# A change to a kernel

A Trainium2 kernel in raw Bass. Each change is traced through the code before it is run; then its result is given, and at the end why.

## The inputs

From the reference program:

~~~python
D_MODEL = 1024
BATCH = 1
SEQ = 128
DEPTH = 2
DEC_BATCH = 1
DEC_SEQ = 1024
PAST_LEN = 128
GRID_W = 64
MIX_W = D_MODEL
MLSTM_W = D_MODEL // 4
MLSTM_HEADS = 4
MLSTM_DH = MLSTM_W // MLSTM_HEADS
N_GATES = 4 * MLSTM_HEADS
CHUNK = 64
CONV_CH = D_MODEL // 4
CONV_WIDTH = 31
CONV_PAD = CONV_WIDTH // 2
MLA_W = D_MODEL // 2
MLA_HEADS = 8
MLA_V = MLA_W // MLA_HEADS
MLA_NOPE = 64
MLA_ROPE = 32
MLA_QK = MLA_NOPE + MLA_ROPE
Q_RANK = 256
KV_RANK = 128
Q_BLOCK = 128
ROPE_BASE = 10000.0
D_FF = (8 * D_MODEL + 3 * 256 - 1) // (3 * 256) * 256
EPS = 1e-6
IN_SIZES = (MLSTM_W, MLSTM_W, MLSTM_W, MLSTM_W, N_GATES, 2 * CONV_CH, Q_RANK, KV_RANK, MLA_ROPE)
IN_COLS = 4 * MLSTM_W + N_GATES + 2 * CONV_CH + Q_RANK + KV_RANK + MLA_ROPE
kernel_name = 'hybrid_mlstm_conv_mla_dit_step'
~~~

The reference program's inputs, by name, type and shape:

~~~text
x_prompt: float32 [1, 128, 1024]
x_sample: float32 [1, 1024, 1024]
cache_ckv: float32 [1, 2, 128, 128]
cache_krope: float32 [1, 2, 128, 32]
state_C: float32 [1, 2, 2, 4, 64, 64]
state_n: float32 [1, 2, 2, 4, 64]
state_m: float32 [1, 2, 2, 4]
c: float32 [1, 1024]
c_ctx: float32 [1024]
w_ada: float32 [2, 1024, 6144]
b_ada: float32 [2, 6144]
norm1_g: float32 [2, 1024]
w_in: float32 [2, 1024, 1968]
b_gates: float32 [2, 16]
mlstm_norm_g: float32 [2, 256]
conv_dw_w: float32 [2, 31, 256]
conv_dw_b: float32 [2, 256]
conv_ln_g: float32 [2, 256]
conv_ln_b: float32 [2, 256]
conv_pw_w: float32 [2, 256, 256]
mla_cq_g: float32 [2, 256]
mla_w_uq: float32 [2, 256, 768]
mla_ckv_g: float32 [2, 128]
mla_w_ukv: float32 [2, 128, 1024]
mla_qn_g: float32 [2, 96]
mla_kn_g: float32 [2, 96]
w_out: float32 [2, 1024, 1024]
norm2_g: float32 [2, 1024]
ffn_w_gu: float32 [2, 1024, 5632]
ffn_w_down: float32 [2, 2816, 1024]
~~~

## The kernel

This version passes the check below. Parts that the changes do not touch are left out, as marked.

~~~python
from contextlib import ExitStack
import concourse.bass as bass
import numpy as np
from concourse import mybir
F32 = mybir.dt.float32
F32R = mybir.dt.float32r
ACT = mybir.ActivationFunctionType
ALU = mybir.AluOpType
AX = mybir.AxisListType
P = 128
D_MODEL = 1024
SEQ = 128
DEC_SEQ = 1024
PAST = 128
DEPTH = 2
# ... lines 16 to 30 left out
EPS = 1e-6
NEG = -1e30
TOK = SEQ + DEC_SEQ
TILES = TOK // P
KC = D_MODEL // P
BLK = 384
NB = TOK // BLK
FC = D_FF // P
# ... lines 39 to 45 left out
V_BADA, V_N1, V_N2, V_MNG, V_DWB, V_LNG, V_LNB, V_CQG, V_CKVG, V_DW = 0, 48, 56, 64, 66, 68, 70, 72, 74, 75
# ... lines 47 to 52 left out
NVEC = V_KC + 1
# ... lines 54 to 58 left out
ADA_PE = 6
ADA_CUTS = (0, 7, 10)
LATE = 24
LAST = 48 - 16 - LATE
STRIDE = 4096
class Chain:
    def __init__(self, eng, sem, layer):
        self.eng, self.sem, self.base, self.n = eng, sem, layer * STRIDE, 0
    def inc(self, ins):
        self.n += 1
        ins.then_inc(self.sem, 1)
    def settle(self, back=0):
        self.eng.wait_ge(self.sem, self.base + (self.n - back))
# ... lines 72 to 74 left out
    def enter(self, i, size):
        self.outer, self.size = (self.base, self.n), size
        self.base, self.n = self.base + self.n + i * size, 0
    def leave(self, count):
        self.settle()
        if self.size > self.n:
            self.eng.sem_inc(self.sem, self.size - self.n)
        self.base, self.n = self.outer[0], self.outer[1] + count * self.size
    def end_layer(self):
        self.settle()
        assert self.n <= STRIDE, self.n
        if STRIDE > self.n:
            self.eng.sem_inc(self.sem, STRIDE - self.n)
class Signal:
    def __init__(self, sem, per_layer, first=0):
# ... lines 90 to 96 stand in the diff
        def sb(name, shape, dt=F32, where=ctx):
            return where.enter_context(nc.sbuf_tensor(name, shape, dt))
        cst = sb("cst", [P, C_ROPE])
# ... lines 100 to 106 stand in the diff
        krt = sb("krt", [P, KTILES, ROPE])
        normed = diag[0:32 * NB, :, :].rearrange("p t n -> p (t n)").rearrange("p (i n) -> p i n", n=BLK)
        mrow = sb("mrow", [DH, 4, TILES])
        wx = ExitStack()
        wada_p = sb("wada_p", [P, ADA_PE, KC, P], F32, wx)
        wada_v = sb("wada_v", [P, 16 - ADA_PE, D_MODEL], F32, wx)
# ... lines 113 to 128 left out
        wada_l = sb("wada_l", [P, 4, KC, P], F32, lx2)
# ... lines 130 to 146 left out
        wada_z = sb("wada_z", [P, 4, TOK], F32, zx)
# ... lines 148 to 151 left out
        z2 = sb("z2", [P, 4, TOK], F32, rest)
# ... lines 153 to 155 left out
        w_raw = sb("w_raw", [P, 2, KC * P], F32, s2)
        w_hi = sb("w_hi", [P, 2, KC * P], F32R, s2)
        w_lo = sb("w_lo", [P, 2, KC * P], F32R, s2)
# ... lines 159 to 166 stand in the diff
        reset = sb("reset", [DH, TOK], F32, s4r)
        ra = sb("ra", [P, TOK], F32, s4r)
# ... lines 169 to 176 left out
        crow = sb("crow", [P, 2, D_MODEL], F32, cx)
# ... lines 178 to 213 left out
        s8 = ExitStack()
# ... lines 215 to 217 left out
        g_hi = sb("g_hi", [P, 2, TOK], F32R, s8)
        g_lo = sb("g_lo", [P, 2, TOK], F32R, s8)
        d_hi = sb("d_hi", [P, 2, D_MODEL], F32R, s8)
# ... lines 221 to 227 stand in the diff
            return ps[:, b:b + n, 0:BLK]
        def blocks(ap):
            return ap.rearrange("p (b n) -> p b n", n=BLK)
        def spread(ap, n):
            return ap.unsqueeze(len(ap.shape)).to_broadcast([*ap.shape, n])
        def sig(name, per, first=0):
            return Signal(ctx.enter_context(nc.semaphore(name)), per, first)
        NG = FC // 2
        const_in = sig("const_in", 0)
        cond_ok = sig("cond_ok", 0)
        vec_in = sig("vec_in", 16)
        crow_in = sig("crow_in", 16)
        crow_ok = sig("crow_ok", 1)
        ada1_in = sig("ada1_in", 16)
        ada1_vin = [sig(f"ada1_vin{i}", 16) for i in range(2)]
        ada1_used = sig("ada1_used", 1)
        ada2_in = [sig(f"ada2_in{i}", LATE // 4 * 16) for i in range(4)]
        ada2_used = sig("ada2_used", LATE)
        ada3_in = [sig(f"ada3_in{i}", LAST // 4 * 16) for i in range(4)]
        ada3_used = sig("ada3_used", LAST)
        mod_ok = sig("mod_ok", 1)
        sq_ok = sig("sq_ok", 2 * KC)
        sq_used = sig("sq_used", 2 * KC)
        rs_var = sig("rs_var", 4)
# ... lines 252 to 254 left out
        rs_rows = sig("rs_rows", 2)
# ... lines 256 to 259 left out
        w_in_ = [sig(f"w_in{i}", 12 * 16) for i in range(2)]
        w_hi_ok = sig("w_hi_ok", 24)
        w_lo_ok = sig("w_lo_ok", 24)
        w_used = sig("w_used", 24)
        z_free_a = sig("z_free_a", 14)
        z_free_d = sig("z_free_d", 10)
# ... lines 266 to 357 left out
        f_gu = sig("f_gu", 6 * NG, first=1)
        f_silu = sig("f_silu", 6 * NG)
        f_act = sig("f_act", 6 * NG, first=1)
# ... lines 361 to 366 stand in the diff
        A = nc.scalar.activation
        V = nc.vector
        MM = nc.tensor.matmul
# ... lines 370 to 380 left out
        def _(sp):
            sp.dma_start(cst[:, :], const[:, 0:C_ROPE]).then_inc(const_in.sem, 16)
# ... lines 383 to 398 stand in the diff
                def ada2(first, last):
# ... lines 400 to 419 stand in the diff
                sp.dma_start(cst_st[:, 1], c0[bass.ds(l, 1)].rearrange("a p d j n -> (a p) d j n")).then_inc(ml_c0.sem, 16)
                sp.wait_ge(cq_ok.sem, cq_ok.at(l, 2))
                sp.dma_start(o_ckv[bass.ds(l, 1)].rearrange("a p n -> (a p) n"), zc(Z_CKV)[:, 0:SEQ]).then_inc(ckv_out.sem, 16)
# ... lines 423 to 426 left out
                sp.dma_start(o_c[bass.ds(l, 1)].rearrange("a p d j n -> (a p) d j n"), cst_st[:, 0]).then_inc(st_out.sem, 16)
                sp.dma_start(o_m[bass.ds(l, 1), 0].rearrange("a p n -> (a p) n"), rb[DH:DH + 4, SEQ - 1:SEQ]).then_inc(st_out.sem, 16)
# ... lines 429 to 438 stand in the diff
                sp.dma_start(krt[:, TILES, :], ctx_kr[bass.ds(l, 1)].rearrange("a p n -> (a p) n")).then_inc(at_in.sem, 16)
                sp.dma_start(rope_in[:, :, :, :], const[:, C_ROPE:NCONST].rearrange("p (w t n) -> p w t n", w=2, n=ROPE)).then_inc(at_in.sem, 16)
                for h in range(2):
                    sp.dma_start(hw[:, h], whd[bass.ds(l, 1), h].rearrange("a p n -> (a p) n")).then_inc(hw_in[h].sem, 16)
# ... lines 443 to 449 left out
                for n in range(16, 24):
                    if n >= 18:
                        sp.wait_ge(w_hi_ok.sem, w_hi_ok.at(l, n - 1))
                        sp.wait_ge(w_lo_ok.sem, w_lo_ok.at(l, n - 1))
                    sp.dma_start(w_raw[:, n % 2], wout[bass.ds(l, 1), n - 16].rearrange("a p n -> (a p) n")) \
                        .then_inc(w_in_[n % 2].sem, 16)
# ... lines 456 to 462 left out
                    sp.dma_start(f_raw[:, slot], src).then_inc(f_in[slot].sem, 16)
                def gu_src(f, part):
# ... lines 465 to 470 stand in the diff
                    for n in range(4):
                        ff(n % 2, f_hi_ok.at(l, g * 6 + (6 + n - 1)),
                           wgu[bass.ds(l, 1), bass.ds(g * 2 + (2 + n // 2), 1), :, n % 2].rearrange("a b p n -> (a b p) n"))
                for n in range(2):
                    ff(n, f_hi_ok.at(l, 6 * (NG - 1) + 4 + n - 1), wdn[bass.ds(l, 1), 2 * (NG - 1) + n].rearrange("a p n -> (a p) n"))
            sp.wait_ge(f_res.sem, f_res.at(DEPTH, 0))
            sp.dma_start(yout, x[:, :, :]).then_inc(y_out.sem, 16)
            sp.wait_ge(y_out.sem, 16)
            sp.wait_ge(ckv_out.sem, ckv_out.at(DEPTH, 0))
            sp.wait_ge(st_out.sem, st_out.at(DEPTH, 0))
            sp.wait_ge(spilled.sem, spilled.at(DEPTH, 0))
        @block.tensor
        def _(pe):
            for s in (f_dn, at_pv, f_gu):
                pe.sem_inc(s.sem, s.first)
# ... lines 486 to 496 stand in the diff
                    pe.wait_ge(rs_inv.sem, rs_inv.at(l, which + 1))
                    for b in range(NB):
                        mm = MM(ps[:, b, 0:BLK], ones[32 * b:32 * b + 1, :], normed[32 * b:32 * b + 1, 2, :], start=True, stop=True)
                    mm.then_inc(rs_row.sem, 1)
                def halves_ok(which, k):
                    s = alo_ok[k % 2]
                    pe.wait_ge(s.sem, s.at(l, which * KC // 2 + k // 2 + 1))
# ... lines 504 to 510 left out
                def chunk3(n):
                    pe.wait_ge(w_lo_ok.sem, w_lo_ok.at(l, n + 1))
                    if n in (3, 5):
                        pe.wait_ge(z_free_d.sem, z_free_d.at(l, n // 2))
                    elif n >= 18:
                        pe.wait_ge(z_free_d.sem, z_free_d.at(l, n - 15))
# ... lines 517 to 524 left out
                    sums(0, c)
                def modulation(bank, c, weights):
# ... lines 527 to 536 stand in the diff
                for k in range(KC):
                    halves_ok(0, k)
# ... lines 539 to 638 left out
                for b in range(NB):
                    for c in range(2):
# ... lines 641 to 647 stand in the diff
                for c in range(2):
                    for t in range(TILES):
                        mm = MM(ps[:, 4, t:t + 1], cvsq[:, c, t * P:(t + 1) * P], ones[:, 0:1],
# ... lines 651 to 773 left out
                for u in range(UNITS):
# ... lines 775 to 781 stand in the diff
                        head(i * 2 + e, e, LATER, True, i + 1)
# ... lines 783 to 791 left out
                pe.wait_ge(z_free_d.sem, z_free_d.at(l, 10))
                rows(1)
                pe.wait_ge(rs_rows.sem, rs_rows.at(l, 2))
# ... lines 795 to 825 left out
                def group(g, v0):
                    for v in range(v0, 6):
                        unit(v, g)
                    unit(0, g + 1)
                    down(g)
# ... lines 831 to 845 left out
        def _(act):
            act.wait_ge(const_in.sem, 48)
# ... lines 848 to 868 stand in the diff
                            ins = A(a_hi[:, c, :], nt[:, 1, :], ACT.Copy)
                        else:
                            for s, part in REQUESTS:
                                ins = A(a_hi[:, c, part], nt[:, 0, part], ACT.Identity, bias=mod[:, 24 * which + c, s:s + 1])
                        ins.then_inc(ahi_ok.sem, 1)
                def w_high(n):
                    act.wait_ge(w_in_[n % 2].sem, w_in_[0].at(l, 16 * (n // 2 + 1)))
# ... lines 876 to 890 stand in the diff
                    if n < 4:
                        if n % 2 == 0:
                            act.wait_ge(w_used.sem, w_used.at(l, n + 1))
                            if n:
                                act.wait_ge(z_free_d.sem, z_free_d.at(l, 1))
                            A(blocks(sigb[:, :]), src, ACT.Sigmoid).then_inc(z_free_a.sem, 1)
                    else:
# ... lines 898 to 904 stand in the diff
                    if n + 2 < 16:
                        w_high(n + 2)
                    if n == 13:
# ... lines 908 to 914 left out
                        A(lf[:, :], ra[0:DH, :], ACT.Ln, bias=ones[0:DH, 0:1]).then_inc(ml_ln.sem, 1)
                act.wait_ge(w_used.sem, w_used.at(l, 16))
                act.wait_ge(z_free_a.sem, z_free_a.at(l, 14))
                A(lsq_b[:, :, :], z2[:, 0:2, :], ACT.Square).then_inc(c_sq.sem, 1)
                A(lsq_a[:, :], z2[:, 2, :], ACT.Square).then_inc(c_sq.sem, 1)
# ... lines 920 to 956 left out
                for c in range(2):
                    aa = A(csq[:, c, :], csq[:, c, :], ACT.Silu, bias=vecs[:, V_LNB + c:V_LNB + c + 1],
                           scale=vecs[:, V_LNG + c:V_LNG + c + 1])
# ... lines 960 to 1040 left out
                with act.Fori(0, H // 2 - 1) as i:
# ... lines 1042 to 1045 left out
                    own.leave(H // 2 - 1)
                head(H - 2, 0, H // 2 - 1, LATER, True, False)
# ... lines 1048 to 1053 stand in the diff
                    square(1, n - 16)
                act.wait_ge(w_used.sem, w_used.at(l, 24))
                def f_high(slot, count, dst, used_sem, used):
                    act.wait_ge(f_in[slot].sem, f_in[0].at(l, count))
                    if used_sem is not None:
                        act.wait_ge(used_sem.sem, used)
                    A(dst, f_raw[:, slot], ACT.Copy).then_inc(f_hi_ok.sem, 1)
                def silu(v, g):
# ... lines 1062 to 1064 left out
                    A(sg[:, v % 2, :], ps[:, 2 * (v % 2), 0:BLK], ACT.Silu).then_inc(f_silu.sem, 1)
                for n in range(2):
                    f_high(n, 16, gu_hi[:, 0, n], None, None)
                norm(1)
# ... lines 1069 to 1074 stand in the diff
                        f_high(n, 32 + g * 48 + 16, d_hi[:, n], f_dn, f_dn.at(l, g * 24))
                    silu(1, g)
                    silu(2, g)
                    for n in range(2):
                        f_high(n, 32 + g * 48 + 32, gu_hi[:, 0, n], f_gu, f_gu.at(l, g * 6 + 3))
                    for v in range(3, 6):
                        silu(v, g)
                    for n in range(2):
                        f_high(n, 32 + g * 48 + 48, gu_hi[:, 1, n], f_gu, f_gu.at(l, g * 6 + 6))
                    silu(0, g + 1)
# ... lines 1085 to 1093 left out
        def _(dve):
            for s in (f_res, at_y, f_act):
                dve.sem_inc(s.sem, s.first)
            dve.wait_ge(const_in.sem, 48)
# ... lines 1098 to 1103 stand in the diff
                    for s in range(2):
                        if own.n > 1:
# ... lines 1106 to 1113 stand in the diff
                        ins = TS(small[:, TILES * i:TILES * (i + 1)], sums, 1.0 / width, EPS, ALU.mult, ALU.add)
                    ins.then_inc(rs_var.sem, 1)
# ... lines 1116 to 1118 left out
                def diagonals(dst=diag, at=0):
                    return TT(dst[:, :, :], ident.unsqueeze(1).to_broadcast([P, TILES, P]), spread(small[:, 40 + at:40 + at + TILES], P), ALU.mult)
                row = flat[:, 0:TOK]
# ... lines 1122 to 1143 stand in the diff
                            s = alo_ok[c % 2]
                            dve.wait_ge(s.sem, s.at(l, which * KC // 2 + c // 2))
                        for s, part in REQUESTS:
# ... lines 1147 to 1153 left out
                    for c in range(0, KC, 2):
                        normalised(c + 1)
                        dve.wait_ge(ahi_ok.sem, ahi_ok.at(l, which * KC + c + 1))
# ... lines 1157 to 1162 left out
                dve.wait_ge(f_res.sem, f_res.at(l, 0))
# ... lines 1164 to 1167 left out
                def late_modulation(first, last):
                    for m in range(first, last):
                        dve.wait_ge(ada2_in[m % 4].sem, ada2_in[m % 4].at(l, 16 * (m // 4 + 1)))
# ... lines 1171 to 1178 stand in the diff
                    TT(u[:, c, CONV_PAD:CONV_PAD + SEQ], ps[:, b0, 0:SEQ], sigb[:, 0:SEQ], ALU.mult)
# ... lines 1180 to 1187 stand in the diff
                        tap = vecs[:, V_DW + c * CONV_WIDTH + k:V_DW + c * CONV_WIDTH + k + 1]
                        if k == 0:
                            own.inc(TS(yc[:, c, 0:Y_LEN], u[:, c, 0:Y_LEN], tap, vecs[:, V_DWB + c:V_DWB + c + 1], ALU.mult, ALU.add))
# ... lines 1191 to 1193 left out
                        else:
                            own.settle()
# ... lines 1196 to 1201 stand in the diff
                V.memset(mrow[:, 0:2, :], 0.0)
                link(V.memset(rr[:, :], 0.0))
# ... lines 1204 to 1263 left out
                for i in range(TILES):
# ... lines 1265 to 1275 left out
                    for d, t in enumerate(tiles):
                        dve.wait_ge(ml_pv.sem, ml_pv.at(l, 2 * i + d + 1))
                        ds = slice(4 * d, 4 * d + 4)
# ... lines 1279 to 1368 left out
                def low_rows(h, e):
                    dve.wait_ge(at_mhi.sem, at_mhi.at(l, h + 1))
                    TT(ql[e][QK:QK + 1, :], flat[QK:QK + 1, 0:TOK], qh[e][QK:QK + 1, :].bitcast(F32), ALU.subtract).then_inc(at_mlo.sem, 1)
                def output(h, e, o):
# ... lines 1373 to 1378 left out
                    TT(ya[half, (e + o) % 2, 0:n], ps[0:DH, bank, 0:n], rec[0:DH, 0:n], ALU.mult).then_inc(at_y.sem, 1)
# ... lines 1380 to 1392 left out
                pointwise_low(0)
                split(0, 0)
# ... lines 1395 to 1403 stand in the diff
                    for e in range(2):
                        head(i * 2 + e, e, True, True)
# ... lines 1406 to 1409 left out
                def f_low(slot, count, dst, hi):
                    dve.wait_ge(f_hi_ok.sem, f_hi_ok.at(l, count))
                    TT(dst, f_raw[:, slot], hi.bitcast(F32), ALU.subtract).then_inc(f_lo_ok.sem, 1)
# ... lines 1413 to 1416 left out
                def residual(dst, bank0, gate, sem):
                    STT(dst[:, 0:SEQ], ps[:, bank0, 0:SEQ], gate[:, 0:1], dst[:, 0:SEQ], ALU.mult, ALU.add)
                    STT(dst[:, SEQ:BLK], ps[:, bank0, SEQ:BLK], gate[:, 1:2], dst[:, SEQ:BLK], ALU.mult, ALU.add)
                    STT(blocks(dst[:, BLK:TOK]), banks(bank0 + 1, 2), gate[:, 1:2], blocks(dst[:, BLK:TOK]),
                        ALU.mult, ALU.add).then_inc(sem, 1)
                for n in range(16, 24):
                    dve.wait_ge(w_used.sem, w_used.at(l, n + 1))
                    residual(x[:, n - 16, :], 3 * (n % 2), mod[:, n, :], z_free_d.sem)
                dve.wait_ge(z_free_d.sem, z_free_d.at(l, 10))
# ... lines 1426 to 1428 left out
                def product(v, g):
# ... lines 1430 to 1433 left out
                    TT(g_lo[:, f, b], at[:, v % 2, :], g_hi[:, f, b].bitcast(F32), ALU.subtract).then_inc(f_act.sem, 1)
                def fold(g):
                    for o in range(KC):
                        gate = mod[:, 40 + o, :]
                        for b in range(NB):
# ... lines 1439 to 1447 left out
                            ins.then_inc(f_res.sem, 1)
                for n in range(2, 4):
                    gu_low(n)
# ... lines 1451 to 1474 stand in the diff
                    product(v, NG - 1)
                fold(NG - 1)
                dve.wait_ge(f_res.sem, f_res.at(l + 1, 0))
                own.end_layer()
        @block.gpsimd
        def _(pool):
            pool.sem_inc(at_done.sem, at_done.first)
            G = nc.gpsimd
            for l in range(DEPTH):
                own = Chain(pool, pool_own, l)
                link = own.link
                def w_low(n):
# ... lines 1487 to 1500 stand in the diff
                    for d, t in enumerate((i, (TILES - i) % TILES)):
                        if i:
                            pool.wait_ge(ml_pv.sem, ml_pv.at(l, 2 * (i - 1) + d + 1))
                        G.tensor_tensor(kw[:, d], kt[:, t, :].rearrange("p (h d) -> p h d", h=HEADS_M),
                                        spread(cols[:, 1, t, 4 * d:4 * d + 4], DH), ALU.mult).then_inc(ml_kw.sem, 1)
                pool.wait_ge(at_in.sem, at_in.at(l, 48))
                for t0, tl, vg in ((0, TILES, V_QN), (TILES, KTILES, V_KN)):
# ... lines 1508 to 1511 left out
                    for b in range(2):
                        ins = G.tensor_tensor(pairs[0][:, :, :, b, :], pairs[1][:, :, :, b, :],
                                              gp[:, :, 1 - b, :].unsqueeze(1).to_broadcast([P, tl, 2, 8]), ALU.mult)
                ins.then_inc(at_tab.sem, 1)
                def first(h):
# ... lines 1517 to 1522 left out
                    for b in range(2):
                        ins = G.tensor_tensor(s_[:, :, :, b, :], x_[:, :, :, 1 - b, :], sines[:, :, :, b, :], ALU.mult)
                    link(ins)
                    G.tensor_tensor(plain, by_cos, by_sin, ALU.add).then_inc(at_rope.sem, 1)
                def low(h, e, i0, o):
# ... lines 1528 to 1531 left out
                    G.tensor_tensor(a_lo[half, chunk, q0:q0 + n], ya[half, (e + o) % 2, 0:n].unsqueeze(1),
                                    a_hi[half, chunk, q0:q0 + n].bitcast(F32), ALU.subtract).then_inc(at_done.sem, 1)
                def head(h, e, i0, i2):
# ... lines 1535 to 1540 left out
                    if isinstance(h, int) and h == H - 1:
# ... lines 1542 to 1544 left out
                        pool.wait_ge(w_lo_ok.sem, w_lo_ok.at(l, 18))
# ... lines 1546 to 1556 left out
                head(H - 1, 1, H // 2 - 1, False)
                pool.wait_ge(at_done.sem, at_done.at(l, 3 * H))
# ... lines 1559 to 1564 stand in the diff
    cst[:, C_ID:C_ID + P] = np.eye(P)
# ... lines 1566 to 1591 left out
def kernel(**inputs):
# ... lines 1593 to 1596 left out
    L = DEPTH
    def fm(a):
        return a.T.reshape(-1, P, a.shape[0]).transpose(1, 0, 2)
    arr = {}
# ... lines 1601 to 1603 left out
    vec = np.zeros((L, P, NVEC), f32)
# ... lines 1605 to 1612 left out
    for part, col in gates.items():
# ... lines 1614 to 1618 left out
    for at, name in ((V_QC, "mla_qn_g"), (V_KC, "mla_kn_g")):
        vec[:, 0:NOPE, at], vec[:, NOPE:, at] = g[name][:, 0:NOPE], 1.0
    arr["vec"] = vec
    arr["const"], arr["mconst"] = constants()
    def tiles(w):
# ... lines 1624 to 1631 stand in the diff
        misc[:, :, part:part + 4] = w[:, :, 1024 + col:1028 + col]
# ... lines 1633 to 1636 left out
    arr["win"] = tiles(np.concatenate(cols, 2)).reshape(L, 16, P, KC * P)
    arr["wout"] = tiles(g["w_out"]).reshape(L, KC, P, KC * P)
# ... lines 1639 to 1649 left out
    arr = {k: np.ascontiguousarray(v) for k, v in arr.items()}
# ... lines 1651 to 1661 left out
    return tuple(np.ascontiguousarray(v) for v in (
        y[None, :SEQ], y[None, SEQ:], ckv, kr, cn[None, ..., :DH], cn[None, ..., DH], r["o_m"].reshape(1, L, 2, HEADS_M)))
~~~

## The check

Each version is built for the chip and then run in the instruction-level simulator with its race detector on. The run must end, and the outputs must be finite and agree with the reference within bounds. A version can fail by a data race, a semaphore race, a deadlock, NaN or inf, wrong values, a read of memory that it has not written, or a refusal by the build. The simulator fills memory that was never written with NaN and refuses most reads of bytes that still belong to an earlier tile.

## Change 1, to the kernel above

~~~diff
--- before.py
+++ after.py
@@ -90,7 +90,7 @@
         self.sem, self.per, self.first = sem, per_layer, first
     def at(self, layer, k):
         return layer * self.per + (k + self.first)
-def build(nc, xin, cvec, crow_d, vec, const, mconst, wada_a, wada_b, win, wout, wgu, wdn, pww, whd, ctx_ckv, ctx_kr,
+def build(nc, xin, cvec, crow_d, vec, const, mconst, wada_a, wada_b, wada_c, win, wout, wgu, wdn, pww, whd, ctx_ckv, ctx_kr,
           c0, yout, o_ckv, o_kr, o_c, o_m, spill):
     ctx = ExitStack()
     with ctx:
@@ -100,7 +100,7 @@
         ident, ones, eps = cst[:, C_ID:C_ID + P], cst[:, C_ONE:C_ONE + P], cst[:, C_EPS:C_EPS + 1]
         vecs = sb("vecs", [P, NVEC])
         cond = sb("cond", [P, KC, 2])
-        mod = sb("mod", [P, 48, 2])
+        mods = sb("mods", [P, DEPTH, 48, 2])
         gain = sb("gain", [P, 2, KC, 2])
         small = sb("small", [P, 64])
         diag = sb("diag", [P, TILES, P])
@@ -159,8 +159,6 @@
         mc = sb("mc", [P, M_RESET], F32, s2)
         sb("s2_at", [P, 2 * KC * P - M_RESET], F32, s2)
         s1 = ExitStack()
-        nsq = sb("nsq", [P, 2, TOK], F32, s1)
-        nt = sb("nt", [P, 2, TOK], F32, s1)
         inv_rows = sb("inv_rows", [P, TOK], F32, s1)
         s1.close()
         s4r = ExitStack()
@@ -221,7 +219,16 @@
         d_lo = sb("d_lo", [P, 2, D_MODEL], F32R, s8)
         sg = sb("sg", [P, 2, BLK], F32, s8)
         at = sb("at", [P, 2, BLK], F32, s8)
+        crow_f = sb("crow_f", [P, 2, D_MODEL], F32, s8)
+        dots = sb("dots", [P, D_MODEL], mybir.dt.bfloat16, s8)
+        wada_f = diag[:, 0:KC, :].rearrange("p t n -> p (t n)")
         s8.close()
+        s9 = ExitStack()
+        sb("s9_at", [P, 14848], F32, s9)
+        n2sq = sb("n2sq", [P, 2, TOK], F32, s9)
+        n2t = sb("n2t", [P, 2, TOK], F32, s9)
+        s9.close()
+        norm_sq, halves = (z2[:, 0:2, :], n2sq), (z2[:, 2:4, :], n2t)
         ps = ctx.enter_context(nc.psum_tensor("ps", [P, 8, 512], F32))
         flat = ps[:, :, :].rearrange("p b n -> p (b n)")
         def banks(b, n=NB):
@@ -361,6 +368,10 @@
         f_dn = sig("f_dn", 24 * NG, first=1)
         f_res = sig("f_res", 24 * NG, first=1)
         y_out = sig("y_out", 0)
+        crow_f_in = sig("crow_f_in", 0)
+        crow_f_ok = sig("crow_f_ok", 0)
+        next_in = sig("next_in", 0)
+        next_used = sig("next_used", 0)
         act_own = ctx.enter_context(nc.semaphore("act_own"))
         dve_own = ctx.enter_context(nc.semaphore("dve_own"))
         pool_own = ctx.enter_context(nc.semaphore("pool_own"))
@@ -383,16 +394,21 @@
             sp.dma_start(cond[:, :, :], cvec).then_inc(const_in.sem, 16)
             sp.dma_start(x[:, :, :], xin).then_inc(const_in.sem, 16)
             for l in range(DEPTH):
+                def load_w_in(n):
+                    sp.dma_start(w_raw[:, n % 2], win[bass.ds(l, 1), n].rearrange("a p n -> (a p) n")) \
+                        .then_inc(w_in_[n % 2].sem, 16)
                 sp.wait_ge(f_gu.sem, f_gu.at(l, 0))
-                sp.dma_start(vecs[:, :], vec[bass.ds(l, 1)].rearrange("a p n -> (a p) n")).then_inc(vec_in.sem, 16)
-                for p in range(2):
-                    part = slice(ADA_CUTS[p], ADA_CUTS[p + 1])
-                    sp.dma_start(wada_v[:, part], wada_b[bass.ds(l, 1), :, part]
-                                 .rearrange("a p c n -> (a p) c n")).then_inc(ada1_vin[p].sem, 16)
-                    if p == 0:
-                        sp.wait_ge(f_res.sem, f_res.at(l, 0))
-                        sp.dma_start(crow[:, :, :], crow_d).then_inc(crow_in.sem, 16)
-                        sp.dma_start(wada_p[:, :, :, :], wada_a[bass.ds(l, 1), :, 0:ADA_PE].rearrange("a p c k n -> (a p) c k n")).then_inc(ada1_in.sem, 16)
+                if l == 0:
+                    sp.dma_start(vecs[:, :], vec[bass.ds(l, 1)].rearrange("a p n -> (a p) n")).then_inc(vec_in.sem, 16)
+                    for p in range(2):
+                        part = slice(ADA_CUTS[p], ADA_CUTS[p + 1])
+                        sp.dma_start(wada_v[:, part], wada_b[:, part]).then_inc(ada1_vin[p].sem, 16)
+                        if p == 0:
+                            sp.dma_start(crow[:, :, :], crow_d).then_inc(crow_in.sem, 16)
+                            sp.dma_start(wada_p[:, :, :, :], wada_a[:, 0:ADA_PE]).then_inc(ada1_in.sem, 16)
+                for n in range(2):
+                    load_w_in(n)
+                sp.wait_ge(f_res.sem, f_res.at(l, 0))
                 sp.wait_ge(const_in.sem, 48)
                 sp.dma_start(spill, x[:, :, :]).then_inc(spilled.sem, 32)
                 sp.dma_start(mc[:, :], mconst[:, 0:M_RESET]).then_inc(ml_in.sem, 16)
@@ -400,20 +416,18 @@
                     for m in range(first, last):
                         if m >= 4:
                             sp.wait_ge(ada2_used.sem, ada2_used.at(l, m - 3))
-                        sp.dma_start(wada_z[:, m % 4, 0:D_MODEL], wada_b[bass.ds(l, 1), :, 16 - ADA_PE + m].rearrange("a p n -> (a p) n")) \
+                        sp.dma_start(wada_z[:, m % 4, 0:D_MODEL], wada_b[:, 16 - ADA_PE + m]) \
                             .then_inc(ada2_in[m % 4].sem, 16)
-                for n in range(16):
-                    if n >= 2:
-                        sp.wait_ge(w_hi_ok.sem, w_hi_ok.at(l, n - 1))
-                        sp.wait_ge(w_lo_ok.sem, w_lo_ok.at(l, n - 1))
-                    sp.dma_start(w_raw[:, n % 2], win[bass.ds(l, 1), n].rearrange("a p n -> (a p) n")) \
-                        .then_inc(w_in_[n % 2].sem, 16)
+                ahead = {3: (0, 4), 5: (4, 9), 7: (9, 13), 8: (13, 17), 9: (17, 21), 10: (21, LATE)}
+                for n in range(2, 16):
+                    sp.wait_ge(w_hi_ok.sem, w_hi_ok.at(l, n - 1))
+                    sp.wait_ge(w_lo_ok.sem, w_lo_ok.at(l, n - 1))
+                    load_w_in(n)
                     if n == 3:
                         sp.wait_ge(nh_ok.sem, nh_ok.at(l, KC))
                         sp.wait_ge(spilled.sem, spilled.at(l, 32))
-                    if 3 <= n < 9:
-                        cuts = (0, 8, 12, 16, 20, 22, LATE)
-                        ada2(cuts[n - 3], cuts[n - 2])
+                    if l == 0 and n in ahead:
+                        ada2(*ahead[n])
                 sp.wait_ge(cv_y.sem, cv_y.at(l, 1))
                 sp.dma_start(reset[:, :], mconst[0:DH, M_RESET:NMC]).then_inc(ml_reset.sem, 16)
                 sp.wait_ge(w_used.sem, w_used.at(l, 16))
@@ -429,10 +443,10 @@
                 sp.dma_start(o_m[bass.ds(l, 1), 1].rearrange("a p n -> (a p) n"), rb[DH + 32:DH + 36, 0:1]).then_inc(st_out.sem, 16)
                 sp.wait_ge(ml_out.sem, ml_out.at(l, 2 * TILES))
                 sp.dma_start(pw[:, :, :, :], pww[bass.ds(l, 1)].rearrange("a p k o n -> (a p) k o n")).then_inc(pw_in.sem, 16)
-                for m in range(LAST):
+                for m in range(LAST if l == 0 else 0):
                     if m >= 4:
                         sp.wait_ge(ada3_used.sem, ada3_used.at(l, m - 3))
-                    sp.dma_start(wada_l[:, m % 4], wada_a[bass.ds(l, 1), :, ADA_PE + m].rearrange("a p k n -> (a p) k n")).then_inc(ada3_in[m % 4].sem, 16)
+                    sp.dma_start(wada_l[:, m % 4], wada_a[:, ADA_PE + m]).then_inc(ada3_in[m % 4].sem, 16)
                 sp.wait_ge(ml_done.sem, ml_done.at(l, 1))
                 sp.wait_ge(st_out.sem, st_out.at(l, 48))
                 sp.dma_start(ctxk[:, :], ctx_ckv[bass.ds(l, 1)].rearrange("a p n -> (a p) n")).then_inc(at_in.sem, 16)
@@ -465,6 +479,10 @@
                     return wgu[bass.ds(l, 1), f, :, part].rearrange("a p n -> (a p) n")
                 for n in range(4):
                     ff(n % 2, f_hi_ok.at(l, n - 1) if n >= 2 else None, gu_src(n // 2, n % 2))
+                if l + 1 < DEPTH:
+                    sp.wait_ge(z_free_d.sem, z_free_d.at(l, 10))
+                    sp.dma_start(vecs[:, :], vec[l + 1]).then_inc(vec_in.sem, 16)
+                    sp.dma_start(crow_f[:, :, :], crow_d).then_inc(crow_f_in.sem, 16)
                 with sp.Fori(0, NG - 1) as g:
                     for n in range(2):
                         ff(n, f_hi_ok.at(l, g * 6 + (4 + n - 1)), wdn[bass.ds(l, 1), bass.ds(g * 2 + n, 1)].rearrange("a b p n -> (a b p) n"))
@@ -486,11 +504,10 @@
             pe.wait_ge(const_in.sem, 48)
             pe.wait_ge(cond_ok.sem, 1)
             for l in range(DEPTH):
-                pe.wait_ge(f_res.sem, f_res.at(l, 0))
                 def sums(which, c):
                     pe.wait_ge(sq_ok.sem, sq_ok.at(l, which * KC + c + 1))
                     for b in range(NB):
-                        mm = MM(ps[32 * b:32 * b + 32, 6, 0:BLK], ones[:, 0:32], nsq[:, c % 2, b * BLK:(b + 1) * BLK],
+                        mm = MM(ps[32 * b:32 * b + 32, 6 * which, 0:BLK], ones[:, 0:32], norm_sq[which][:, c % 2, b * BLK:(b + 1) * BLK],
                                 start=(c == 0), stop=(c == KC - 1))
                     mm.then_inc(sq_used.sem, 1)
                 def rows(which):
@@ -527,10 +544,11 @@
                     for k in range(KC):
                         mm = MM(ps[:, bank, 2 * c:2 * c + 2], weights[:, k, :], cond[:, k, :], start=(k == 0), stop=(k == KC - 1))
                     return mm
-                pe.wait_ge(ada1_in.sem, ada1_in.at(l, 16))
-                for c in range(ADA_PE):
-                    mm = modulation(7, c, wada_p[:, c])
-                mm.then_inc(ada1_used.sem, 1)
+                if l == 0:
+                    pe.wait_ge(ada1_in.sem, ada1_in.at(l, 16))
+                    for c in range(ADA_PE):
+                        mm = modulation(7, c, wada_p[:, c])
+                    mm.then_inc(ada1_used.sem, 1)
                 rows(0)
                 pe.wait_ge(rs_rows.sem, rs_rows.at(l, 1))
                 pe.wait_ge(w_lo_ok.sem, w_lo_ok.at(l, 2))
@@ -641,7 +659,7 @@
                         mm = MM(ps[:, 5 + b, 0:BLK], ones, csq[:, c, b * BLK:(b + 1) * BLK], start=(c == 0), stop=(c == 1))
                 mm.then_inc(cv_sum.sem, 1)
                 def last_modulation(first, last):
-                    for m in range(first, last):
+                    for m in range(first, last) if l == 0 else ():
                         pe.wait_ge(ada3_in[m % 4].sem, ada3_in[m % 4].at(l, 16 * (m // 4 + 1)))
                         modulation(3, m, wada_l[:, m % 4]).then_inc(ada3_used.sem, 1)
                 pe.wait_ge(cv_sq.sem, cv_sq.at(l, 1))
@@ -775,7 +793,8 @@
                     max_unit(0, 0, u, True)
                 max_rows(0)
                 pe.wait_ge(cv_done.sem, cv_done.at(l, 2))
-                pe.wait_ge(mod_ok.sem, mod_ok.at(l, 1))
+                if l == 0:
+                    pe.wait_ge(mod_ok.sem, mod_ok.at(l, 1))
                 head(0, 0, FIRST, True, 1)
                 with pe.Fori(0, H // 2 - 1) as i:
                     for e in range(2):
@@ -848,21 +867,25 @@
             A(cond[:, :, :], cond[:, :, :], ACT.Silu).then_inc(cond_ok.sem, 1)
             for l in range(DEPTH):
                 own = Chain(act, act_own, l)
+                mod = mods[:, l]
                 def root(n, k):
                     act.wait_ge(rs_var.sem, rs_var.at(l, k))
                     A(small[:, 20:20 + n], small[:, 0:n], ACT.Sqrt).then_inc(rs_root.sem, 1)
                 def square(which, c):
                     if which:
                         act.wait_ge(z_free_d.sem, z_free_d.at(l, 2 + c + 1))
+                    else:
+                        act.wait_ge(f_res.sem, f_res.at(l, 3 * (c + 1) - 24 if l else 0))
                     if c >= 2:
                         act.wait_ge(sq_used.sem, sq_used.at(l, which * KC + c - 1))
-                    A(nsq[:, c % 2, :], x[:, c, :], ACT.Square).then_inc(sq_ok.sem, 1)
+                    A(norm_sq[which][:, c % 2, :], x[:, c, :], ACT.Square).then_inc(sq_ok.sem, 1)
                 def norm(which):
                     act.wait_ge(rs_var.sem, rs_var.at(l, (1, 4)[which]))
                     A(normed[:, 1, :], normed[:, 0, :], ACT.Sqrt).then_inc(rs_root.sem, 1)
                     act.wait_ge(rs_row.sem, rs_row.at(l, which + 1))
                     A(blocks(inv_rows[:, :]), banks(0), ACT.Copy).then_inc(rs_rows.sem, 1)
                 def highs(which):
+                    nt = halves[which]
                     for c in range(KC):
                         act.wait_ge(nh_ok.sem, nh_ok.at(l, which * KC + c + 1))
                         if c % 2:
@@ -876,15 +899,19 @@
                     if n >= 2:
                         act.wait_ge(w_used.sem, w_used.at(l, n - 1))
                     A(w_hi[:, n % 2, :], w_raw[:, n % 2, :], ACT.Copy).then_inc(w_hi_ok.sem, 1)
-                act.wait_ge(f_res.sem, f_res.at(l, 0))
+                if l:
+                    for n in range(2):
+                        w_high(n)
+                nc.scalar.preload_act_table(ACT.Sqrt)
                 for c in range(KC):
                     square(0, c)
-                    if c == 3:
+                    if c == 3 and l == 0:
                         act.wait_ge(crow_in.sem, crow_in.at(l, 16))
                         A(crow[:, :, :], crow[:, :, :], ACT.Silu).then_inc(crow_ok.sem, 1)
                 norm(0)
-                w_high(0)
-                w_high(1)
+                if l == 0:
+                    for n in range(2):
+                        w_high(n)
                 highs(0)
                 for n in range(16):
                     src = banks(3 * (n % 2))
@@ -898,7 +925,7 @@
                         act.wait_ge(w_used.sem, w_used.at(l, n + 1))
                         if n == 5:
                             act.wait_ge(spilled.sem, spilled.at(l, 32))
-                        if n == 9:
+                        if n == 9 and l == 0:
                             act.wait_ge(ada2_used.sem, ada2_used.at(l, LATE))
                         c = Z_MISC if n == 4 else n - 5
                         A(blocks(zc(c)), src, ACT.Copy, scale=SCALE_M if c < Z_K else 1.0).then_inc(z_free_a.sem, 1)
@@ -1048,6 +1075,7 @@
                 head(H - 1, 1, H // 2 - 1, FIRST, False, False, before=H // 2 - 1)
                 head(H - 1, 1, H // 2 - 1, LATER, False, False)
                 yhigh(H - 1, 1, H // 2 - 1, 2)
+                nc.scalar.preload_act_table(ACT.Sqrt)
                 for n in range(16, 24):
                     if n + 2 < 24:
                         w_high(n + 2)
@@ -1069,6 +1097,9 @@
                 for n in range(2):
                     f_high(n, 32, gu_hi[:, 1, n], None, None)
                 highs(1)
+                if l + 1 < DEPTH:
+                    act.wait_ge(crow_f_in.sem, 16)
+                    A(crow_f[:, :, :], crow_f[:, :, :], ACT.Silu).then_inc(crow_f_ok.sem, 1)
                 silu(0, 0)
                 def group(g):
                     for n in range(2):
@@ -1098,6 +1129,7 @@
             for l in range(DEPTH):
                 own = Chain(dve, dve_own, l)
                 link = own.link
+                mod = mods[:, l]
                 TT, TS, STT = V.tensor_tensor, V.tensor_scalar, V.scalar_tensor_tensor
                 dve.wait_ge(vec_in.sem, vec_in.at(l, 16))
                 def modulation(c, weights, scratch):
@@ -1106,8 +1138,8 @@
                             own.settle(1)
                         own.inc(V.tensor_tensor_reduce(scratch[s], weights, crow[:, s, :], 1.0, vecs[:, V_BADA + c:V_BADA + c + 1],
                                                        ALU.mult, ALU.add, mod[:, c, s:s + 1]))
-                def norm_gain(w, vn):
-                    scale = mod[:, 8 + 24 * w:16 + 24 * w, :]
+                def norm_gain(w, vn, of=l):
+                    scale = mods[:, of, 8 + 24 * w:16 + 24 * w, :]
                     link(STT(gain[:, w], scale, 1.0, spread(vecs[:, vn:vn + KC], 2), ALU.add, ALU.mult))
                 def root(k, *groups):
                     for i, (sums, width) in enumerate(groups):
@@ -1122,22 +1154,29 @@
                 def first_modulation(part):
                     dve.wait_ge(ada1_vin[part].sem, ada1_vin[part].at(l, 16))
                     for j in range(ADA_CUTS[part], ADA_CUTS[part + 1]):
-                        modulation(ADA_PE + j, wada_v[:, j, :], (nt[:, 0, 0:D_MODEL], nt[:, 1, 0:D_MODEL]))
+                        modulation(ADA_PE + j, wada_v[:, j, :], (z2[:, 2, 0:D_MODEL], z2[:, 3, 0:D_MODEL]))
+                def w_low(n):
+                    dve.wait_ge(w_hi_ok.sem, w_hi_ok.at(l, n + 1))
+                    TT(w_lo[:, n % 2, :], w_raw[:, n % 2, :], w_hi[:, n % 2, :].bitcast(F32), ALU.subtract).then_inc(w_lo_ok.sem, 1)
                 def norm(which):
-                    if which == 0:
+                    nt = halves[which]
+                    if which == 0 and l == 0:
                         dve.wait_ge(crow_ok.sem, crow_ok.at(l, 1))
                         first_modulation(0)
                     dve.wait_ge(sq_used.sem, sq_used.at(l, (which + 1) * KC))
-                    TS(normed[:, 0, :], ps[0:32 * NB, 6, 0:BLK], 1.0 / D_MODEL, EPS, ALU.mult, ALU.add).then_inc(rs_var.sem, 1)
+                    TS(normed[:, 0, :], ps[0:32 * NB, 6 * which, 0:BLK], 1.0 / D_MODEL, EPS, ALU.mult, ALU.add).then_inc(rs_var.sem, 1)
                     dve.wait_ge(rs_root.sem, rs_root.at(l, (1, 4)[which]))
                     V.reciprocal(normed[:, 2, :], normed[:, 1, :]).then_inc(rs_inv.sem, 1)
-                    if which == 0:
+                    if which == 0 and l == 0:
                         dve.wait_ge(ada1_used.sem, ada1_used.at(l, 1))
                         first_modulation(1)
                         own.inc(TT(mod[:, 0:ADA_PE, :], ps[:, 7, 0:2 * ADA_PE].rearrange("p (j s) -> p j s", s=2),
                                    spread(vecs[:, V_BADA:V_BADA + ADA_PE], 2), ALU.add))
                         own.settle()
                         norm_gain(0, V_N1)
+                    if which == 0:
+                        w_low(0)
+                        w_low(1)
                     dve.wait_ge(rs_rows.sem, rs_rows.at(l, which + 1))
                     def normalised(c):
                         if c >= 2:
@@ -1171,8 +1210,7 @@
                         modulation(16 + m, wada_z[:, m % 4, 0:D_MODEL], (yc[:, 0, 0:D_MODEL], yc[:, 1, 0:D_MODEL]))
                         own.settle()
                         dve.sem_inc(ada2_used.sem, 1)
-                for c in range(2):
-                    late_modulation((0, 5)[c], (5, 16)[c])
+                def gated(c):
                     dve.wait_ge(w_used.sem, w_used.at(l, 2 * c + 2))
                     dve.wait_ge(z_free_a.sem, z_free_a.at(l, c + 1))
                     b0, at0 = 3, SEG + CONV_PAD
@@ -1180,8 +1218,23 @@
                     TT(u[:, c, at0:at0 + BLK - SEQ], ps[:, b0, SEQ:BLK], sigb[:, SEQ:BLK], ALU.mult)
                     TT(blocks(u[:, c, at0 + BLK - SEQ:at0 + DEC_SEQ]), banks(b0 + 1, 2), blocks(sigb[:, BLK:TOK]),
                        ALU.mult).then_inc(z_free_d.sem, 1)
-                late_modulation(16, LATE)
-                norm_gain(1, V_N2)
+                w_low(2)
+                w_low(3)
+                gated(0)
+                if l == 0:
+                    late_modulation(0, 2)
+                w_low(4)
+                if l == 0:
+                    late_modulation(2, 5)
+                w_low(5)
+                gated(1)
+                n = 6
+                if l == 0:
+                    for first in range(5, LATE, 4):
+                        late_modulation(first, min(first + 4, LATE))
+                        w_low(n)
+                        n += 1
+                    norm_gain(1, V_N2)
                 dve.wait_ge(z_free_d.sem, z_free_d.at(l, 2))
                 for k in range(CONV_WIDTH):
                     for c in range(2):
@@ -1196,6 +1249,9 @@
                             STT(csq[:, c, 0:SEQ], u[:, c, k:k + SEQ], tap, yc[:, c, 0:SEQ], ALU.mult, ALU.add)
                             ins = STT(csq[:, c, SEQ:TOK], u[:, c, SEG + k:SEG + k + DEC_SEQ], tap, yc[:, c, SEG:SEG + DEC_SEQ],
                                       ALU.mult, ALU.add)
+                    if k % 3 == 2 and n < 16:
+                        w_low(n)
+                        n += 1
                 ins.then_inc(cv_y.sem, 1)
                 dve.wait_ge(ml_reset.sem, ml_reset.at(l, 16))
                 dve.wait_ge(ml_ln.sem, ml_ln.at(l, 1))
@@ -1395,9 +1451,10 @@
                 pointwise_low(1)
                 max_rows(0, 0, True)
                 low_rows(0, 0)
-                dve.wait_ge(ada3_used.sem, ada3_used.at(l, LAST))
-                TT(mod[:, 48 - LAST:48, :], ps[:, 3, 0:2 * LAST].rearrange("p (j s) -> p j s", s=2),
-                   spread(vecs[:, V_BADA + 48 - LAST:V_BADA + 48], 2), ALU.add).then_inc(mod_ok.sem, 1)
+                if l == 0:
+                    dve.wait_ge(ada3_used.sem, ada3_used.at(l, LAST))
+                    TT(mod[:, 48 - LAST:48, :], ps[:, 3, 0:2 * LAST].rearrange("p (j s) -> p j s", s=2),
+                       spread(vecs[:, V_BADA + 48 - LAST:V_BADA + 48], 2), ALU.add).then_inc(mod_ok.sem, 1)
                 split(1, 1)
                 with dve.Fori(0, H // 2 - 1) as i:
                     own.enter(i, 32)
@@ -1451,24 +1508,49 @@
                 for s in alo_ok:
                     dve.wait_ge(s.sem, s.at(l, KC))
                 product(0, 0)
-                def group(g):
+                def next_modulation(m):
+                    if m >= 48:
+                        return
+                    if m == 0:
+                        dve.wait_ge(vec_in.sem, vec_in.at(l + 1, 16))
+                        dve.wait_ge(crow_f_ok.sem, 1)
+                    dve.wait_ge(next_in.sem, 16 * (m + 1))
+                    for s in range(2):
+                        own.settle()
+                        own.inc(V.tensor_tensor_reduce(dots[:, :], wada_f, crow_f[:, s, :], 1.0, vecs[:, V_BADA + m:V_BADA + m + 1],
+                                                       ALU.mult, ALU.add, mods[:, l + 1, m, s:s + 1]))
+                    own.settle()
+                    dve.sem_inc(next_used.sem, 1)
+                def group(g, ahead=None):
                     for n in range(2):
                         f_low(n, 4 + g * 6 + n + 1, d_lo[:, n], d_hi[:, n])
                     product(1, g)
+                    if ahead is not None:
+                        next_modulation(ahead)
                     product(2, g)
                     for n in range(2):
                         f_low(n, 6 + g * 6 + n + 1, gu_lo[:, 0, n].rearrange("p k n -> p (k n)"), gu_hi[:, 0, n].rearrange("p k n -> p (k n)"))
                     for v in range(3, 6):
                         product(v, g)
+                        if ahead is not None:
+                            next_modulation(ahead + v - 2)
                     for n in range(2):
                         f_low(n, 8 + g * 6 + n + 1, gu_lo[:, 1, n].rearrange("p k n -> p (k n)"), gu_hi[:, 1, n].rearrange("p k n -> p (k n)"))
                     fold(g)
                     product(0, g + 1)
-                group(0)
-                with dve.Fori(0, NG - 2) as g:
-                    own.enter(g, 16)
-                    group(g + 1)
-                    own.leave(NG - 2)
+                    if ahead is not None:
+                        next_modulation(ahead + 4)
+                if l + 1 < DEPTH:
+                    for g in range(NG - 1):
+                        group(g, 5 * g)
+                    norm_gain(0, V_N1, l + 1)
+                    norm_gain(1, V_N2, l + 1)
+                else:
+                    group(0)
+                    with dve.Fori(0, NG - 2) as g:
+                        own.enter(g, 16)
+                        group(g + 1)
+                        own.leave(NG - 2)
                 for n in range(2):
                     f_low(n, 4 + (NG - 1) * 6 + n + 1, d_lo[:, n], d_hi[:, n])
                 for v in range(1, 6):
@@ -1487,14 +1569,11 @@
                     pool.wait_ge(w_hi_ok.sem, w_hi_ok.at(l, n + 1))
                     G.tensor_tensor(w_lo[:, n % 2, :], w_raw[:, n % 2, :], w_hi[:, n % 2, :].bitcast(F32), ALU.subtract).then_inc(w_lo_ok.sem, 1)
                 def low_halves(which):
+                    nt = halves[which]
                     for c in range(1, KC, 2):
                         pool.wait_ge(ahi_ok.sem, ahi_ok.at(l, which * KC + c + 1))
                         G.tensor_tensor(a_lo[:, c, :], nt[:, 1, :], a_hi[:, c, :].bitcast(F32), ALU.subtract).then_inc(alo_ok[1].sem, 1)
-                w_low(0)
-                w_low(1)
                 low_halves(0)
-                for n in range(2, 16):
-                    w_low(n)
                 pool.wait_ge(ml_cols.sem, ml_cols.at(l, 1))
                 pool.wait_ge(ml_kv_a.sem, ml_kv_a.at(l, TILES))
                 for i in range(TILES):
@@ -1559,6 +1638,12 @@
                 for n in range(18, 24):
                     w_low(n)
                 low_halves(1)
+                if l + 1 < DEPTH:
+                    pool.wait_ge(rs_rows.sem, rs_rows.at(l, 2))
+                    for m in range(48):
+                        if m:
+                            pool.wait_ge(next_used.sem, m)
+                        pool.dma_start(wada_f, wada_c[:, m]).then_inc(next_in.sem, 16)
                 own.end_layer()
 def constants():
     cst = np.zeros((P, NCONST), np.float32)
@@ -1624,8 +1709,9 @@
         n = w.shape[2] // P
         return w.reshape(L, -1, P, n, P).transpose(0, 3, 2, 1, 4)
     wa = tiles(g["w_ada"])
-    arr["wada_a"] = np.concatenate([wa[:, 0:ADA_PE], wa[:, 48 - LAST:]], 1).transpose(0, 2, 1, 3, 4)
-    arr["wada_b"] = g["w_ada"][:, :, ADA_PE * P:(48 - LAST) * P].reshape(L, D_MODEL, -1, P).transpose(0, 3, 2, 1)
+    arr["wada_a"] = np.concatenate([wa[0, 0:ADA_PE], wa[0, 48 - LAST:]], 0).transpose(1, 0, 2, 3)
+    by_row = g["w_ada"].reshape(L, D_MODEL, -1, P).transpose(0, 3, 2, 1)
+    arr["wada_b"], arr["wada_c"] = by_row[0, :, ADA_PE:48 - LAST], by_row[1]
     w = g["w_in"]
     misc = np.zeros((L, D_MODEL, P), f32)
     for part, col in gates.items():
~~~

### Trace

1. Hunks in diff order.
   - `build` gains `wada_c`; `mod` becomes `mods[P, DEPTH, 48, 2]`.
   - `nsq` and `nt` leave `s1`, so `inv_rows` moves to the base of `s1`.
   - `s8` gains `crow_f` and `dots` (bf16); `wada_f` views `diag`; `s9` adds `n2sq` and `n2t`; norm 0 now uses `z2`.
   - Four semaphores are new: `crow_f_in`, `crow_f_ok`, `next_in`, `next_used`.
   - SP loads W_in chunks 0 and 1 before the `f_res` wait, runs ada loads for layer 0 only, reschedules `ada2`, and reloads `vecs` during layer 0's FFN.
   - PE drops its `f_res` wait; `sums` uses bank `6 * which`; modulation and the `mod_ok` wait are for l == 0.
   - ACT: `square` waits per chunk; early `w_high`; two table preloads; Silu of `crow_f`.
   - DVE: takes `w_low` for n < 16, adds `gated`, adds `next_modulation`, and unrolls the FFN in layer 0.
   - Pool: drops `w_low(0..15)` and issues 48 DMAs.
   - Host: new layouts of `wada_a`, `wada_b`, `wada_c`.

2. Host shapes. LAST = 48-16-24 = 8. `by_row` is [L,128,48,1024], so `wada_b` is [128,34,1024] and 34 = 10+24. `wada_b[:, 16 - ADA_PE + m]` reaches index 33. `wada_a` is [128,14,KC,128], with 6+7 = 13 as its last index. `wada_c[:, m]` is [128,1024], matching `wada_f` (8×128). Shapes agree.

3. Does the new interleaving of `late_modulation` with `w_low` deadlock? DVE in layer 0 runs low(2), low(3), gated(0), mod 0-1, low(4), mod 2-4, low(5), gated(1), then mod 5-8, low 6; 9-12, low 7; 13-16, low 8; 17-20, low 9; 21-23, low 10.
   - m=4 is loaded at SP n=5, which needs `w_lo_ok` 4 (chunk 3); that is earlier on DVE.
   - m=9..12 come at n=7, needing low(5), which is done. m=13..16 come at n=8, needing low(6), done. m=17..20 come at n=9, needing low(7), done. m=21..23 come at n=10, needing low(8), done.
   - low(10) needs w_high(10), issued after ACT evacuates n=8. ACT blocks at n=9 on `ada2_used` 24, and no modulation needs anything past evacuation 8.
   - Chunk 3 waits `z_free_d` 1, from gated(0), which needs `w_used` 2. Chunk 5 waits gated(1), which needs `w_used` 4. No cycle appears.

4. Are all 16 lows issued? Layer 0 leaves the loop with n=11; layer 1 has n=6. The test `k % 3 == 2` holds at k=2,5,...,29, ten slots, so layer 1 reaches 15 exactly and layer 0 finishes at k=14. ACT issues w_high(15) before the n == 13 block, so low(15) does not wait on that block.

5. `w_lo_ok` now has two incrementing engines. Pool's w_low(16) waits on `w_hi_ok` 17, whose load SP issues after `w_used` 16. PE reached that after DVE's sixteenth increment. The order holds.

6. Early square in layer 1: `f_res.at(l, 3 * (c + 1) - 24)`. NG = 11, since D_FF = 2816 and FC = 22. For c=0 this is 264+1-21 = 244. The last fold starts at 241 and adds three per o, so 244 is exactly x chunk 0 complete; c=7 gives 265.

7. PE lost its `f_res` wait. Sums in layer 1 write bank 0 while folds may still read the down banks. Silu reads banks `2 * (v % 2)`, and every product precedes the last down, so bank 0 has been read. `rows(0)` and later matmuls follow `rs_inv`, which DVE issues after its own folds. `TS(normed...)` reads bank 0 before `rs_inv`, so `rows(0)` overwriting bank 0 is ordered. For norm 1 the bank is 6, as before.

8. `z2` as norm scratch: when is it overwritten? The first z write that avoids the `spilled` wait is n=4 (Z_MISC). It follows `w_used` 5, and PE's first chunk consumes every a_lo half. All readers of `halves[0]` are therefore finished, Pool included.

9. `n2sq` and `n2t` start 59392 bytes past the base of `s9`. The left-out `s8` tensors fix what lies there; if they are one f_raw pair and gu_hi/gu_lo, 40960+18432 = 59392 is the start of `d_hi`, and `n2t` ends within `sg`. Then is `silu(0, 0)` into `sg` a race with Pool's `low_halves(1)`? Silu waits for unit 0, which waits for all halves through `alo_ok`. The d_hi and d_lo writes also follow that. Ordered.

10. `wada_f` lies over `normed`. Pool waits `rs_rows.at(l, 2)`, which ACT raises after PE's `rs_row`, after the last read of `normed`. Each DMA waits `next_used` m, raised after `own.settle()`, so one is in flight and `16 * (m + 1)` means landed: the Trainium skill says only the full 16 means all data landed, and warns about two in-flight DMAs sharing one semaphore. Layer 1 writes `normed` on DVE after the last read was settled.

11. Count of modulations: groups g=0..9 call 5g..5g+4, so m runs 0..49 and 48, 49 return at once. All 48 DMAs are consumed. DVE's unrolled groups 0..9 equal group(0) plus nine loop trips, so `f_act` and `f_res` counts are unchanged.

12. `vecs` reload waits `z_free_d` 10, which follows conv, attention and norm gain reads. DVE waits `vec_in.at(l + 1, 16)` = 32 before use. `norm_gain(..., l + 1)` overwrites `gain` after norm 1 consumed it. ACT's layer-1 bias reads of `mods` follow `nh_ok` from DVE. `crow_f` is read after Silu through `crow_f_ok`.

13. Early `load_w_in` waits `f_gu.at(l, 0)`, all units done. Where `s2` sits relative to `s8` is in left-out lines. `w_hi` follows through `w_in_`, and `w_lo` follows DVE's own folds. In layer 0 the old code also loaded `w_raw` without waiting for the ada buffers to be consumed.

14. `dots` is bf16 while the sum lands in fp32 `mods`. Does rounding reach the sum? The skill gives VectorE compute as FP32 internal; `dots` is never read. The operands are SBUF tensors on full partitions and one pointer scalar.

15. Weighing: counts, semaphore targets and readers all close on printed lines; address overlaps rest partly on unseen allocations. The riskiest access is the DMA into `wada_f` over `normed`, closed by `pool.wait_ge(rs_rows.sem, rs_rows.at(l, 2))` and `next_used`. The forecast is a pass, with residual doubt over `z2` and `crow_f` placement and the bf16 output.

Verdict before the run: it passes the check (chance of passing: 71 in 100).

### Result

The version passed the check. It also gave the right result on a Trainium2 chip.

## Why change 1 passed

A near version failed with a data race:

~~~text
PsumBankConflict: PSUM bank conflict (core 0): DVE READ(ps) and the earlier PE WRITE(ps) both use PSUM bank 6, partitions 0-31, and nothing orders them: the earlier instruction is PE instruction #8441 and engine DVE is only synchronized with PE instructions through #8431.
Prior Instruction I-5832 :  PE Matmult wait:S[sq_ok]>=18 out=[dt.float32@ps_set+3072:[[4096, 32], [1, 384]]] in=[dt.float32@z2_set+1152:[[4608, 128], [1, 384]], dt.float32@cst_set+128:[[257, 128], [1, 32]]] start_tensor_calc=False stop_tensor_calc=False tile_size=(128, 32) tile_position=(0, 0) 
[cut]
~~~

From that version to this one:

~~~diff
--- before.py
+++ after.py
@@ -508,5 +508,5 @@
                     pe.wait_ge(sq_ok.sem, sq_ok.at(l, which * KC + c + 1))
                     for b in range(NB):
-                        mm = MM(ps[32 * b:32 * b + 32, 6, 0:BLK], ones[:, 0:32], norm_sq[which][:, c % 2, b * BLK:(b + 1) * BLK],
+                        mm = MM(ps[32 * b:32 * b + 32, 6 * which, 0:BLK], ones[:, 0:32], norm_sq[which][:, c % 2, b * BLK:(b + 1) * BLK],
                                 start=(c == 0), stop=(c == KC - 1))
                     mm.then_inc(sq_used.sem, 1)
@@ -1165,5 +1165,5 @@
                         first_modulation(0)
                     dve.wait_ge(sq_used.sem, sq_used.at(l, (which + 1) * KC))
-                    TS(normed[:, 0, :], ps[0:32 * NB, 6, 0:BLK], 1.0 / D_MODEL, EPS, ALU.mult, ALU.add).then_inc(rs_var.sem, 1)
+                    TS(normed[:, 0, :], ps[0:32 * NB, 6 * which, 0:BLK], 1.0 / D_MODEL, EPS, ALU.mult, ALU.add).then_inc(rs_var.sem, 1)
                     dve.wait_ge(rs_root.sem, rs_root.at(l, (1, 4)[which]))
                     V.reciprocal(normed[:, 2, :], normed[:, 1, :]).then_inc(rs_inv.sem, 1)
~~~

The place where it could most easily have broken is layer 1's early norm. `square(0, c)` waits only `3 * (c + 1) - 24`, so for c=1 the value is 264 - 18 + 1 = 247. DVE then still has six of the last fold's eight output chunks to finish. PE's sums therefore run beside DVE's PSUM reads.

The near version wrote these sums to bank 6. Its message names that write, `S[sq_ok]>=18` (layer 1, c=1, 16 + 2), against a DVE read of bank 6, partitions 0-31. The reading instruction is cut off; it is likely the fold of a later chunk.

`ps[32 * b:32 * b + 32, 6 * which, 0:BLK]` moves norm 0 to bank 0, and the `TS` read follows it. The printed `silu` reads bank `2 * (v % 2)`, so in the printed lines bank 0 is last used by unit 4, before the last fold; the banks of `product` and `fold` are in left-out lines. The wait for 244 in `square`, passed on by `sq_ok`, orders those accesses. `rows(0)` rewrites bank 0 only after `rs_inv`, which DVE raises after its read. Norm 1 keeps bank 6, because `residual` reads banks 0 to 5 meanwhile.

The deciding rule is in the message and the Trainium skill's PSUM page: two engines on one bank and quadrant need an order, whatever the address.

The trace in hindsight. The forecast was right. Step 7 decided it: sums write bank 0 "while folds may still read the down banks", and bank 0 has already been read by then. Step 6 supplies the wait for 244, which, passed on by `sq_ok`, also covers this order. Step 7 named bank 6 only as norm 1's bank, and not as the place where layer 1's early sums would collide with DVE, which is where the near version failed. Steps 9 and 13 rested on left-out allocations, and step 8 on the left-out layout of z; the simulator pass settles these placements for the simulator. The stated right result on the chip covers the bf16 `dots` doubt of step 14 for that run.

To carry over. When a matmul is allowed to start before another engine's last PSUM reads are over, list the banks those remaining reads still use and check that the early writes go to a bank whose last reader an actual wait covers.
